# A change to a kernel

A Trainium2 kernel in Tile. Each change is traced through the code before it is run; then its result is given, and at the end why.

## The inputs

From the reference program:

~~~python
D_MODEL = 2048
BATCH = 1
SEQ = 512
DEPTH = 1
HEAD_DIM = 128
N_HEADS_A = D_MODEL // 256
N_KV_A = max(1, N_HEADS_A // 4)
N_HEADS_B = D_MODEL // 256
GRID_W = 64
NA_ROWS = 8
NA_COLS = 16
Q_BLOCK = 128
ROPE_THETA = 10000.0
ROPE_AXIS_DIM = HEAD_DIM // 2
D_FF = -(-(8 * D_MODEL) // (3 * 256)) * 256
NORM_EPS = 1e-6
IN_SPLITS = (
    N_HEADS_A * HEAD_DIM,
    N_KV_A * HEAD_DIM,
    N_KV_A * HEAD_DIM,
    N_HEADS_B * HEAD_DIM,
    N_HEADS_B * HEAD_DIM,
    N_HEADS_B * HEAD_DIM,
    D_MODEL,
    D_MODEL,
)
D_IN = sum(IN_SPLITS)
kernel_name = "hybrid_gqa_natten_gated_encoder_block"
_drawn_inputs = setup_inputs
def setup_inputs(seed: int = 0) -> dict:
    key = jax.random.key(seed)
    ks = jax.random.split(key, 20)
    f32 = jnp.float32
    D = D_MODEL
    def w(k, shape, fan_in):
        return jax.random.normal(k, shape, f32) * (fan_in ** -0.5)
    def gain(k, shape):
        return 1.0 + 0.05 * jax.random.normal(k, shape, f32)
    return {
        "x": jax.random.normal(ks[0], (BATCH, SEQ, D), f32),
        "c": jax.random.normal(ks[1], (BATCH, D), f32),
        "w_ada": w(ks[2], (DEPTH, D, 6 * D), D) * 0.5,
        "b_ada": 0.02 * jax.random.normal(ks[3], (DEPTH, 6 * D), f32),
        "norm1_w": gain(ks[4], (DEPTH, D)),
        "w_in": w(ks[5], (DEPTH, D, D_IN), D),
        "q_norm_w": gain(ks[6], (DEPTH, HEAD_DIM)),
        "k_norm_w": gain(ks[7], (DEPTH, HEAD_DIM)),
        "nat_rpb": 0.1 * jax.random.normal(ks[8], (DEPTH, N_HEADS_B, 2 * NA_ROWS - 1, 2 * NA_COLS - 1), f32),
        "w_oa": w(ks[9], (DEPTH, N_HEADS_A * HEAD_DIM, D), N_HEADS_A * HEAD_DIM),
        "w_ob": w(ks[10], (DEPTH, N_HEADS_B * HEAD_DIM, D), N_HEADS_B * HEAD_DIM),
        "w_out": w(ks[11], (DEPTH, D, D), D),
        "norm2_w": gain(ks[12], (DEPTH, D)),
        "w_ffn_gate": w(ks[13], (DEPTH, D, D_FF), D),
        "w_ffn_up": w(ks[14], (DEPTH, D, D_FF), D),
        "w_ffn_down": w(ks[15], (DEPTH, D_FF, D), D_FF),
        "final_w": gain(ks[16], (D,)),
    }
def setup_inputs(seed=0):
    import zlib
    import numpy as np
    out = dict(_drawn_inputs(seed))
    spreads = {}
    factors = {'b_ada': 3.074,
     'norm1_w': 8.0,
     'q_norm_w': 8.0,
     'k_norm_w': 8.0,
     'nat_rpb': 8.0,
     'norm2_w': 3.782}
    for name, (base, spread) in spreads.items():
        noise = np.random.default_rng([zlib.crc32(name.encode()), seed]).standard_normal(out[name].shape)
        drawn = base * np.exp(spread * noise) if base else spread * noise
        out[name] = __import__('jax').numpy.asarray(drawn.astype(out[name].dtype))
    for name, factor in factors.items():
        out[name] = (out[name] * factor).astype(out[name].dtype)
    return out
~~~

## The kernel

This version passes the check below. Parts that the changes do not touch are left out, as marked.

~~~python
import collections
import functools
import itertools
from contextlib import ExitStack
import numpy as np
import concourse.bass as bass
import concourse.tile as tile
from concourse import mybir
from concourse._compat import with_exitstack
from concourse.masks import make_identity
F32 = mybir.dt.float32
F32R = mybir.dt.float32r
# ... lines 13 to 15 left out
P = 128
D = 2048
T = 512
NT = T // P
KT = D // P
HD = 128
GRID_W = 64
ROWS = T // GRID_W
WIN = 16
HALF = WIN // 2
DFF = 5632
FT = DFF // P
EPS = 1e-6
# ... lines 29 to 38 stand in the diff
def grid_order(a):
    n, d = a.shape
    return np.ascontiguousarray(a.reshape(GRID_W, ROWS, d).transpose(1, 0, 2)).reshape(n, d)
def ada_columns(w):
    both = np.stack([w[:, D:2 * D], w[:, :D]])
    return np.ascontiguousarray(both.reshape(2, D, KT, P).transpose(2, 0, 3, 1)).reshape(2 * D, D)
def rope_tables():
    t = np.arange(T)
    row = (t // GRID_W).astype(np.float32)
    col = (t % GRID_W).astype(np.float32)
    ax = HD // 2
    inv = (np.float32(10000.0) ** (-np.arange(0, ax, 2, dtype=np.float32) / np.float32(ax))).astype(np.float32)
    ang = np.concatenate([row[:, None] * inv[None], col[:, None] * inv[None]], axis=-1).astype(np.float32)
    cos = np.repeat(np.cos(ang).astype(np.float32), 2, axis=1)
    sin = np.repeat(np.sin(ang).astype(np.float32), 2, axis=1)
# ... lines 54 to 74 stand in the diff
    small = ctx.enter_context(tc.tile_pool(name="small", bufs=4))
    ps = ctx.enter_context(tc.tile_pool(name="ps", bufs=1, space=bass.MemoryType.PSUM))
    edge = ctx.enter_context(tc.tile_pool(name="edge", bufs=1, side="right"))
    edge.tile([P, 56], F32, name="edge")
    wp = tc.alloc_tile_pool(name="wp", bufs=3, side="right")
    io = tc.alloc_tile_pool(name="io", bufs=3, side="right")
    aside = tc.alloc_tile_pool(name="aside", bufs=2, side="right")
    wbufs = {"raw": 4, "w": 3, "at": 0}
    wq = None
    taken = collections.Counter()
    def buffer(tag, shape, dt, first, name=None):
        more = {"raw": 1, "whl": 2}[tag] if wq else 0
        taken[tag] += 1
        n = taken[tag] % (first + more)
        return (wp if n < first else wq).tile(shape, dt, tag=tag, name=name or tag, bufs=first if n < first else more)
    def restart():
        taken.update({t: -1 - taken[t] for t in ("raw", "whl")})
    def raw_tile(name="raw"):
        return buffer("raw", [P, 1024], F32, wbufs["raw"], name)
    def wtiles(name="whl"):
        at = wbufs["at"]
        w = buffer("whl", [P, 2048 + 64], F32R, wbufs["w"], name)
        return [w[:, at + e * 1024:at + (e + 1) * 1024] for e in range(2)]
    dram = ctx.enter_context(tc.tile_pool(name="dram", bufs=1, space=bass.MemoryType.DRAM))
    def bank(tag):
        return ps.tile([P, 512], F32, tag=tag, name=tag, bufs={"mm": 4, "S": 2, "T": 1, "Y": 1}[tag])
# ... lines 101 to 105 left out
    def split(hi, lo, src, eng=V):
        S.activation(hi, src, AF.Copy)
        eng.tensor_sub(lo, src, hi)
    def pair(pool, tag, width, bufs):
        return (pool.tile([P, width], F32R, tag=tag + "h", name=tag + "h", bufs=bufs),
                pool.tile([P, width], F32R, tag=tag + "l", name=tag + "l", bufs=bufs))
# ... lines 112 to 115 left out
    def unit(w, k0, nk, c0, ncol):
        raw = raw_tile()
        r3 = raw[:, :nk * ncol].rearrange("p (k n) -> p k n", k=nk)
        nc.sync.dma_start(r3, w[k0 * P:(k0 + nk) * P, c0:c0 + ncol].rearrange("(k p) n -> p k n", p=P))
        return raw[:, :nk * ncol], r3
    def wsplit(w, k0, nk, c0, ncol, eng=V):
        raw, _ = unit(w, k0, nk, c0, ncol)
        hi, lo = wtiles()
        split(hi[:, :nk * ncol], lo[:, :nk * ncol], raw, eng)
        v = lambda t: t[:, :nk * ncol].rearrange("p (k n) -> p k n", k=nk)
        return v(hi), v(lo)
    bg = []
    later = []
    soon = []
# ... lines 130 to 144 stand in the diff
        due = [f for n, f in soon if n <= 0]
        soon[:] = [(n - 1, f) for n, f in soon if n > 0]
        for f in due:
            f()
        if later:
# ... lines 150 to 156 stand in the diff
            try:
                next(bg[0])
            except StopIteration:
                bg.pop(0)
                advance()
    def form1(ws, c0, g, xs, banks, evac, eng=V):
        nk = 8 // g
        n = len(xs)
        for k0 in range(0, n, nk):
            m = min(nk, n - k0)
            for w, bs in zip(ws, banks):
                hi, lo = wsplit(w, k0, m, c0, g * P, eng)
                for kk in range(m):
                    xh, xl = xs[k0 + kk]
                    for j in range(g):
                        sl = slice(j * P, (j + 1) * P)
                        mm3(bs[j], hi[:, kk, sl], lo[:, kk, sl], xh, xl, k0 + kk == 0, k0 + kk == n - 1)
# ... lines 174 to 177 left out
    def form2(w, c0, xs, evac, r0=0, eng=V, tiles=range(NT), tags=("mm",) * NT):
        n = len(xs)
        banks = {i: bank(tags[i]) for i in tiles}
        for k0 in range(0, n, 2):
            m = min(2, n - k0)
            hi, lo = wsplit(w, r0 + k0, m, c0, 512, eng)
            for kk in range(m):
                xh, xl = xs[k0 + kk]
                for i in tiles:
                    sl = slice(i * P, (i + 1) * P)
# ... lines 188 to 200 left out
        V.scalar_tensor_tensor(r, t, 1.5, r, op0=ALU.add, op1=ALU.mult)
        return r
    def square(src, acc):
        junk = io.tile([P, 512], F32, tag="io", name="junk")
        S.activation(junk, src, AF.Square, accum_out=acc)
    def row_rstd(acc):
        ssq = small.tile([P, 1], F32, tag="ssq", name="ssq")
        V.reduce_sum(ssq, acc, axis=AX.X)
        return rsqrt_mean(ssq, D, 1)
    p_x = tc.alloc_tile_pool(name="p_x", bufs=1, side="right")
    vrow = io.tile([P, 512], F32, tag="io", name="vrow")[:112, :P]
    row = lambda ap: ap.rearrange("o (k p) -> (o k) p", p=P)
# ... lines 213 to 222 left out
    vps = bank("Y")
# ... lines 224 to 226 left out
    with tc.high_priority():
        S.activation(cact, vps[:, 0:16], AF.Silu, bias=z)
# ... lines 229 to 237 left out
    accp = aside
    def ada_units(cols, w):
        nj = len(cols)
        nk = 1024 // (nj * w)
        for k0 in range(0, KT, nk):
            raw = raw_tile()
            r4 = raw.rearrange("p (k c n) -> p k c n", k=nk, c=nj)
            for j, col in enumerate(cols):
                src = w_ada[k0 * P:(k0 + nk) * P, col:col + w]
                nc.sync.dma_start(r4[:, :, j], src.rearrange("(k p) n -> p k n", p=P))
            yield k0, raw
    def ada_acc(cols, w):
        acc = accp.tile([P, 1024], F32, tag="acc", name="acc", bufs=2)
        n = len(cols) * w
        for k0, raw in ada_units(cols, w):
            for e in range(2):
# ... lines 254 to 262 stand in the diff
        V.tensor_add(s[:, sl], y[:, :n], b_s[:, sl])
        V.tensor_add(t[:, sl], y[:, n:2 * n], b_t[:, sl])
        V.scalar_tensor_tensor(s[:, sl], s[:, sl], 1.0, nw[:, sl], op0=ALU.add, op1=ALU.mult)
    def ada_mod(sh, sc, k0, n, to):
        for acc in ada_acc((sc + k0 * P, sh + k0 * P), n * P):
            if acc is None:
                yield
        def total():
            y = bank(mod["bank"])
            for j in range(2 * n):
                nc.tensor.matmul(y[:, j:j + 1], acc[:, j * P:(j + 1) * P], ones[:, 0:1], start=True, stop=True)
            ada_done(y, k0, n, *to)
        soon.append((1, total))
    def ada_gate(col, q, dst):
        for acc in ada_acc((col + q * 512,), 512):
            if acc is None:
                yield
        def total():
            y = bank(mod["bank"])
            nc.tensor.matmul(y, ones, acc[:, :512], start=True, stop=True)
            o = io.tile([P, 512], F32, tag="io", name="ada_o")
            nc.sync.dma_start(o[0:1, :], b_ada[:, col + q * 512:col + (q + 1) * 512])
            V.tensor_add(o[0:1, :], o[0:1, :], y[0:1, :])
            nc.sync.dma_start(dst[q], o[0:1, :])
        soon.append((1, total))
# ... lines 288 to 306 left out
    turn = itertools.cycle("SST")
# ... lines 308 to 334 left out
    sg_b = [dram.tile([P, T], F32, name=f"sgb{j}") for j in range(KT)]
    kv_b = [bank("mm") for _ in range(NT)]
    hT = []
    sn = const.tile([P, KT], F32, name="sn")
    V.scalar_tensor_tensor(sn, b_sc1, 1.0, n1, op0=ALU.add, op1=ALU.mult)
    def ada1_part(k, j, y):
        raw = p_x.tile([P, D], F32, tag="raw", name="raw", bufs=3)
        (nc.sync if 2 * k + j < 3 else nc.gpsimd).dma_start(raw, ada1_w[(2 * k + j) * P:(2 * k + j + 1) * P, :])
        V.scalar_tensor_tensor(raw, raw, 1.0, call, op0=ALU.mult, op1=ALU.mult, accum_out=y)
# ... lines 344 to 352 left out
    def features(k0, k1):
        with tc.high_priority():
            for k in range(k0, k1):
                hf = io.tile([P, T], F32, tag="io", name="hf")
                V.scalar_tensor_tensor(hf, xnT[k], s1[:, k:k + 1], r, op0=ALU.mult, op1=ALU.mult)
                hT.append(pair(p_h, f"h{k}", T, 1))
                hi, lo = hT[k]
                S.activation(hi, hf, AF.Identity, bias=t1[:, k:k + 1])
                V.scalar_tensor_tensor(lo, hf, t1[:, k:k + 1], hi, op0=ALU.add, op1=ALU.subtract)
    A_ENDS, B_ENDS = (0, 1, 2, 4, 8, 12, 16), (0, 2, 6, 10, 14, 16)
    GROUPS = ((QA, q_acc, A_ENDS), (GA, g_acc[:4], A_ENDS), (GA + 512, g_acc[4:8], B_ENDS), (GA + 1024, g_acc[8:], B_ENDS))
    ada1_part(0, 0, p_x.tile([P, 24], F32, tag="first", name="ada_y", bufs=1)[:, 0:1])
    r = token_rstd()
    ada1_part(0, 1, p_x.tile([P, 24], F32, tag="second", name="ada_y", bufs=1)[:, 0:1])
    g1_d, g2_d = ([dram.tile([1, 512], F32, name=f"g{n}d{q}") for q in range(4)] for n in (1, 2))
    mods.extend(ada_mod(3 * D, 4 * D, k, 2, (s2, b_sc2, n2, t2, b_sh2)) for k in range(0, KT, 2))
    mods.extend(ada_gate(2 * D, q, g1_d) for q in range(4))
    mods.extend(ada_gate(5 * D, q, g2_d) for q in range(4))
    for k1 in range(1, KT + 1):
        features(k1 - 1, k1)
        if k1 <= 2 or k1 % 2 == 0:
            a0 = k1 - (1 if k1 <= 2 else 2)
            ks = range(a0, k1)
            hi, lo = wsplit(w_in, a0, len(ks), KA, 512)
            for k in ks:
                for i in range(NT):
                    sl = slice(i * P, (i + 1) * P)
                    nc.tensor.matmul(kv_b[i], hT[k][0][:, sl], hi[:, k - a0], start=k == 0, stop=False)
                    nc.tensor.matmul(kv_b[i], hT[k][0][:, sl], lo[:, k - a0], start=False, stop=False)
                for i in range(NT):
                    sl = slice(i * P, (i + 1) * P)
                    nc.tensor.matmul(kv_b[i], hT[k][1][:, sl], hi[:, k - a0], start=False, stop=k == KT - 1)
# ... lines 385 to 389 left out
        for c0, accs, ends in GROUPS:
# ... lines 391 to 394 left out
            for k in range(a0, k1, 2):
                m = min(2, k1 - k)
                hi, lo = wsplit(w_in, k, m, c0, 512)
                ws.update({k + e: (hi[:, e], lo[:, e]) for e in range(m)})
            for i, acc in enumerate(accs):
                sl = slice(i * P, (i + 1) * P)
                b = bank(next(turn))
                for k in range(a0, k1):
                    (wh, wl), (hh, hl) = ws[k], hT[k]
                    if accs is q_acc:
                        mm3(b, hh[:, sl], hl[:, sl], wh, wl, k == a0, k == k1 - 1)
                    else:
                        mm3(b, wh[:, sl], wl[:, sl], hh, hl, k == a0, k == k1 - 1)
                if a0 == 0:
                    S.activation(acc, b, AF.Copy)
# ... lines 410 to 416 stand in the diff
    for j in range(12):
        nc.sync.dma_start(sg_a[j], g_acc[j])
# ... lines 419 to 425 stand in the diff
    def gates(dst, base, j0, j1, eng=V):
        for j in range(j0, j1, 2):
            form1([w_in], base + j * P, 2, hT, [[bank("mm"), bank("mm")]], keep_gate(dst[j:]), eng)
    p_a = tc.alloc_tile_pool(name="p_a", bufs=1, side="right")
    nc.sync.dma_start(rp, rope.rearrange("p (i s d) -> p i s d", i=NT, s=2))
    nw = {}
    for nm, w in (("q", q_norm_w), ("k", k_norm_w)):
        nw[nm] = small.tile([P, HD], F32, tag=f"nw{nm}", name=f"nw{nm}", bufs=1)
        nc.sync.dma_start(nw[nm], w.partition_broadcast(P).rearrange("p o d -> p (o d)"))
    def head_ssq(src, nh, acc):
        for h in range(nh):
            junk = io.tile([P, 512], F32, tag="io", name="junk")[:, :HD]
            S.activation(junk, src[:, h * HD:(h + 1) * HD], AF.Square, accum_out=acc[:, h:h + 1])
    def norm_rope(src, nh, i, r, w, dst):
        n = nh * HD
        h3 = lambda a: a[:, :n].rearrange("p (h d) -> p h d", h=nh)
        bt = lambda a: a.unsqueeze(1).to_broadcast([P, nh, a.shape[1]])
        a, b, rot = (p_a.tile([P, 512], F32, tag="rt", name="rt", bufs=3) for _ in range(3))
        for h in range(nh):
            hs = slice(h * HD, (h + 1) * HD)
            V.scalar_tensor_tensor(b[:, hs], src[:, hs], r[:, h:h + 1], w, op0=ALU.mult, op1=ALU.mult)
# ... lines 447 to 456 left out
    def rstds(srcs, nh):
        ssq = small.tile([P, 16], F32, tag="ssq16", name="ssq16")[:, :NT * nh]
        for i, src in enumerate(srcs):
            head_ssq(src, nh, ssq[:, nh * i:nh * i + nh])
        r = rsqrt_mean(ssq, HD, NT * nh)
        return [r[:, nh * i:nh * i + nh] for i in range(NT)]
    def normed(srcs, nh, w, dst):
        rs = rstds(srcs, nh)
        for i, r in enumerate(rs):
            norm_rope(srcs[i], nh, i, r, w, dst)
            yield
    def values():
        for i in range(NT):
            v = st(F32R)
            vA.append((v[:, :256], v[:, 256:]))
            split(*vA[i], kv[i][:, 256:])
# ... lines 473 to 475 left out
    q = pair(p_a, "q", 4 * T, 1)
    bg.extend([normed(kv, 2, nw["k"], kT), normed(q_acc, 4, nw["q"], q), values()])
    q1 = [st(F32) for _ in range(NT)]
    mod["steps"] = 1
    form2(w_in, QA + 512, hT, lambda i, b: S.activation(q1[i], b, AF.Copy))
    mod["steps"] = 0
    while bg or soon:
# ... lines 483 to 491 stand in the diff
        V.tensor_scalar(mx, mx, -scale, None, op0=ALU.mult)
        e = pool.tile([P, 512], F32, tag="e", name="e", bufs=bufs)[:, :w]
        sm = small.tile([P, 1], F32, tag="sm", name="sm")
        S.activation(e, src, AF.Exp, bias=mx, scale=scale, accum_out=sm)
# ... lines 496 to 502 left out
    def att_a(h, q, j, kv):
        kh, kl = (t[:, kv * T:(kv + 1) * T] for t in kT)
        vs = slice(kv * HD, (kv + 1) * HD)
        pts = []
        for i in range(NT):
            if i % 2 == 0:
                pts.append(pair(p_a, "pt", 2 * T, 3))
            sl = slice(j * T + i * P, j * T + (i + 1) * P)
            sc = bank("S")
            mm3(sc, q[0][:, sl], q[1][:, sl], kh, kl, True, True)
            e = softmax(p_a, sc, SCALE, T)
            tp = bank("T")
# ... lines 515 to 517 left out
            split(hi, lo, tp.rearrange("p (k q) -> p k q", k=NT))
        yb = bank("Y")
        for n, pt in enumerate(pts):
            ys = yb[:, n * 256:(n + 1) * 256]
            for k in range(NT):
                ks = slice(k * 256, (k + 1) * 256)
# ... lines 524 to 527 left out
    q = pair(p_a, "q", 4 * T, 1)
    bg.append(normed(q1, 4, nw["q"], q))
    gates(sg_a, GA, 12, 16)
    while bg or soon:
        pump()
    for h in range(4):
# ... lines 534 to 543 stand in the diff
    def half(t, n=2):
        return t.rearrange("p (a q n) -> p a q n", q=2, n=256) if n == 2 else t.rearrange("p (q n) -> p q n", q=2)
    def form_pool(name, side):
        return tc.alloc_tile_pool(name=name, bufs=1, side=side, reuse_waits="tile")
    def split7(parts, tiles, kinds):
        d = {}
        for (src, views), (hi, lo), rs in zip(parts, tiles, kinds):
            split(hi, lo, src)
# ... lines 552 to 554 left out
    def wforms(w, k0, c0, turned=False):
        rt = []
        for a in range(2):
            raw, r3 = unit(w, k0 + 2 * a, 2, c0, 512)
            rt.append((raw, r3[:, :, :256], r3[:, :, 256:]))
        (_, b11, b12), (r1, b21, b22) = rt
        ta = wq.tile([P, 1024], F32, tag="ta", name="ta", bufs=2)
        tb = wq.tile([P, 1024], F32, tag="tb", name="tb", bufs=1)
        t1, t2_ = (half(ta)[:, a] for a in range(2))
        t3, t4 = (half(tb)[:, a] for a in range(2))
# ... lines 565 to 569 left out
        col = lambda e: lambda t: t.rearrange("p (q n) -> p q n", q=2)[:, :, e * 256:(e + 1) * 256]
# ... lines 571 to 574 left out
    def group7(wsrc, xs, order, dst, turned=False, after=None):
        bk = {r: bank(BANK[r]) for r in ORDER}
        for n, s in enumerate(order):
            w = wsrc(s)
            for r in ORDER:
                (wh, wl), (xh, xl) = w[r], xs[s][r]
                for q in range(2):
                    for c in range(2):
                        o = bk[r][:, c * 256:(c + 1) * 256]
                        cs = slice(c * P, (c + 1) * P)
# ... lines 585 to 587 left out
                        else:
                            mm3(o, wh[:, q, cs], wl[:, q, cs], xh[:, q], xl[:, q], first, last, skip_group_check=True)
# ... lines 590 to 592 left out
        (d11, d12), (d21, d22) = dst
        with tc.high_priority():
            p1 = io.tile([P, 512], F32, tag="io", name="p1").rearrange("p (c n) -> p c n", c=2)
# ... lines 596 to 609 left out
    restart()
    wq = form_pool("wq", "right")
    x_in = [form_pool(f"x{s}", "left") for s in range(KT // 4)]
    c_in = form_pool("cin", "right")
# ... lines 614 to 620 stand in the diff
        sa0, sa1, sb0, sb1 = (half(t)[:, n] for t in (sa, sb) for n in range(2))
        V.tensor_add(sa0, a21, a22)
        V.tensor_sub(sa1, sa0, a11)
        V.tensor_sub(sb1, a12, sa1)
        V.tensor_sub(sb0, a11, a21)
        x56, x3 = pair(x_in[s], "x56", 1024, 1), pair(x_in[s], "x3", 512, 1)
        split(*x56, sa)
        split(*x3, sb[:, 512:])
        for q in range(2):
            split(*(t[:, 256:] for t in hT[4 * s + q]), sb[:, q * 256:(q + 1) * 256])
        plain = lambda j, t: tuple(Blocks([hT[4 * s + 2 * j + q][e][:, t * 256:(t + 1) * 256] for q in range(2)])
                                   for e in range(2))
        d = {1: plain(0, 0), 7: plain(0, 1), 2: plain(1, 0), 4: plain(1, 1), 3: tuple(half(t, 1) for t in x3)}
        d.update({r: tuple(half(t)[:, n] for t in x56) for n, r in enumerate((5, 6))})
        return d
    hx = {s: h_forms(s) for s in range(KT // 4)}
# ... lines 637 to 643 stand in the diff
        c = c_in.tile([P, 2048], F32, tag="c", name="cin", bufs=1)
        if turned:
            v = c.rearrange("p (t c n) -> p t c n", t=2, c=2)
            dst = [[v[:, t, :, f * 256:(f + 1) * 256] for f in range(2)] for t in range(2)]
        else:
            v = quads(c)
            dst = (v[:, 0, 0], v[:, 1, 0]), (v[:, 0, 1], v[:, 1, 1])
# ... lines 651 to 657 stand in the diff
    while soon:
        pump()
    wbufs["at"] = 0
# ... lines 661 to 664 left out
    wq = None
    restart()
    p_h.release()
# ... lines 668 to 695 stand in the diff
        pt = [t.rearrange("p (k q) -> p k q", k=NT) for t in pair(p_b, "pt", NT * T, 1)]
        for i in range(NT):
            sl = slice(i * P, (i + 1) * P)
            k0, k1 = KR[i]
            w = (k1 - k0) * P
            sc = bank("S")
            ks = slice(k0 * P, k1 * P)
            mm3(sc[:, :w], q[0][:, sl], q[1][:, sl], k[0][:, ks], k[1][:, ks], True, True)
            s = p_b.tile([P, 384], F32, tag="sb", name="sb", bufs=2)[:, :w]
            V.scalar_tensor_tensor(s, sc[:, :w], SCALE, bm[:, MS[i]:MS[i] + w], op0=ALU.mult, op1=ALU.add)
            e = softmax(p_b, s, 1.0, w, 3, True)
            tp = bank("T")
            for j in range(k1 - k0):
                nc.tensor.transpose(tp[:, j * P:(j + 1) * P], e[:, j * P:(j + 1) * P], ident)
            split(pt[0][:, k0:k1, sl], pt[1][:, k0:k1, sl], tp[:, :w].rearrange("p (k q) -> p k q", q=P))
        yb = bank("Y")
        qr = {0: (0, 2), 1: (0, 3), 2: (1, 4), 3: (2, 4)}
        for n, kk in enumerate((1, 2, 0, 3)):
            a, b = qr[kk]
            qs = slice(a * P, b * P)
# ... lines 716 to 729 stand in the diff
        def __getitem__(self, ix):
            t, c = divmod(ix[1].start // P, 2)
            return self.t[:, t, c * P:(c + 1) * P]
    def gated(src, out):
# ... lines 734 to 740 stand in the diff
        return evac
    src_a = [(t, j < 12) for j, t in enumerate(sg_a)]
    src_b = [(t, False) for t in sg_b[:8]]
    src_b += [(quads(group_d[GB + 1024 + g * 512])[:, a, :, q, :], False) for g in range(2) for a in range(2) for q in range(2)]
    yA = [attended(h, p_ya) for h in range(8)]
    ma = []
    for h in range(8):
        if h % 4 == 0:
            v = [loaded(group_d[VB + h // 4 * 512][:, i * 512:(i + 1) * 512], pair(p_b, "v", 512, NT)) for i in range(NT)]
        qh, kh = head(QB, h), head(KB, h)
        att_b(h, qh, kh, v, slice(h % 4 * HD, (h % 4 + 1) * HD))
        ma.append(p_ml.tile([P, 1024], F32, tag=f"m{h}l", name=f"ma{h}", bufs=1))
        form1([w_oa], h * 256, 2, yA, [[bank("mm"), bank("mm")]],
              gated(src_a[2 * h:], lambda j: ma[-1][:, j * 512:(j + 1) * 512]))
    p_ya.release()
    p_b.release()
    p_mh = tc.alloc_tile_pool(name="p_mh", bufs=1, side="left", reuse_waits="tile")
    gpool = tc.alloc_tile_pool(name="gpool", bufs=1, side="left", reuse_waits="tile")
    p_y = tc.alloc_tile_pool(name="p_y", bufs=1, side="right", reuse_waits="tile")
    gate = gpool.tile([P, D], F32, name="gate1")
    accp = gpool
# ... lines 762 to 768 stand in the diff
        form1([w_ob], n * 256, 2, yB, [[bank(tag), bank(tag)]], gated(src_b[2 * n:], lambda j: os[j]))
        for e in range(2):
            V.tensor_add(os[e], os[e], ma[n][:, e * 512:(e + 1) * 512])
        mx.append((p_mh.tile([P, 1024], F32R, tag=f"m{n}h", name=f"m{n}h", bufs=1),
                   p_ml.tile([P, 1024], F32R, tag=f"m{n}l", name=f"m{n}l", bufs=1)))
        for e in range(2):
            (mh, ml), o3 = (half(t)[:, :, e] for t in mx[n]), os[e].rearrange("p (t n) -> p t n", t=2)
            if n + 1 < KT // 2:
                split(mh, ml, o3)
# ... lines 778 to 782 left out
    aside.release()
    restart()
    wq = tc.alloc_tile_pool(name="wq", bufs=1, side="right", reuse_waits="tile")
    x2_d = dram.tile([P, NT, D], F32, name="x2d")
    p_r = tc.alloc_tile_pool(name="p_r", bufs=1, side="right", reuse_waits="tile")
    xc = {cc: p_r.tile([P, NT, 512], F32, tag=f"x{cc}", name=f"x{cc}") for cc in (3, 2)}
    xn = [None, None, xc[2], p_r.tile([P, NT, 512], F32, tag="n3", name="n3")]
    xc.update({cc: p_r.tile([P, NT, 512], F32, tag=f"x{cc}", name=f"x{cc}") for cc in (0, 1)})
    xn[:2] = xc[0], xc[1]
    sq2 = [small.tile([P, 4], F32, tag=f"sq{i}", name=f"sq{i}", bufs=1) for i in range(NT)]
    x3d = xp.rearrange("(i p) d -> p i d", p=P)
# ... lines 794 to 797 left out
    for cc in range(4):
        later.extend([lambda: None] * (2 if cc == 0 else 3))
        later.append(functools.partial(load_x, cc))
    def residual(cc, g, ssq, eng, x, keep=None):
        cs = slice(cc * 512, (cc + 1) * 512)
        def evac(i, b):
            o = io.tile([P, 512], F32, tag="io", name="ro")
# ... lines 805 to 823 left out
    turn = itertools.cycle("SST")
# ... lines 825 to 828 left out
    def h2_part(s, a, t):
        tp = bank(next(turn))
# ... lines 831 to 834 left out
        for q in range(2):
            k = 4 * s + 2 * a + q
            S.activation(feature(s, a, t)[:, q], tp[:, q * 256:(q + 1) * 256].rearrange("p (c n) -> p c n", c=2),
                         AF.Identity, scale=s2[:, k:k + 1], bias=t2[:, k:k + 1])
        split(*(quarter(h, t) for h in mx[2 * s + a]), feature(s, a, t))
    def first_half():
        for _ in range(4):
# ... lines 842 to 844 left out
                h2_part(s, a, 0)
                yield
    for cc in range(2):
# ... lines 848 to 857 stand in the diff
        w_out_pass(cc, (2, 3))
    while bg or soon:
        pump()
    norm((2, 3))
    gpool.release()
    def xsums(s, sa=None, sb=None):
        sa = sa or wq.tile([P, 1024], F32, tag="ta", name="sa", bufs=2)
        sb = sb or wq.tile([P, 1024], F32, tag="tb", name="sb", bufs=1)
# ... lines 866 to 872 left out
    def xforms(pool, s, sa, sb):
        blk = lambda w, n: w[:, n * 512:(n + 1) * 512].rearrange("p (q n) -> p q n", q=2)
        x56, x3 = pair(pool, "x56", 1024, 1), pair(pool, "x3", 512, 1)
        split(*x56, sa)
        split(*x3, sb[:, 512:])
        split(*(h[:, 512:] for h in mx[2 * s]), sb[:, :512])
        d = {r: tuple(blk(h, n) for h in mx[2 * s + j]) for r, j, n in ((1, 0, 0), (7, 0, 1), (2, 1, 0), (4, 1, 1))}
        d.update({r: tuple(blk(h, n) for h in x56) for n, r in enumerate((5, 6))})
# ... lines 881 to 926 left out
    def ff_pair(unit_, a, hl, queue=nc.gpsimd):
        raw = raw_tile("ffr")
# ... lines 929 to 931 left out
    def first_pairs():
        early[0] = ff_pair(0, 0, [wq.tile([P, 1024], F32R, tag="ta", name=f"e0{t}", bufs=2) for t in "hl"], nc.sync)
        e1, _ = c_tile(F32R, "e1")
        early[1] = ff_pair(0, 1, [e1[:, :1024], e1[:, 1024:]], nc.sync)
    for n in range(FU):
        cs = []
        for w in (w_gate, w_up):
# ... lines 939 to 944 left out
            dst = (v[:, 0, 0], v[:, 1, 0]), (v[:, 0, 1], v[:, 1, 1])
# ... lines 946 to 953 left out
        for a in range(2):
            sl = slice(a * 1024, (a + 1) * 1024)
# ... lines 956 to 960 left out
    p_s = form_pool("p_s", "left")
    p_e = form_pool("p_e", "right")
    p_s.tile([P, 16], F32, name="s_edge")
    slots = [[p_s.tile([P, n], F32R, tag=f"s{j}{n}", name=f"s{j}") for n in (4096, 3072)] for j in range(2)]
# ... lines 965 to 967 left out
    def acc_tile():
        return p_e.tile([P, NT, 512], F32, tag="acc", name="acc", bufs=2)
# ... lines 970 to 973 left out
        def __init__(self, u0, pairs, off, at=0):
# ... lines 975 to 989 left out
        sb = wq.tile([P, 1024], F32, tag="tb", name="sb", bufs=1)
# ... lines 991 to 996 left out
        for src, t, at, n, rs in ((o, low, 0, 1024, (2, 4)), (a11, low, 2048, 512, (1,)), (sb, big, 2048, 1024, (7, 3)),
                                  (sa, big, 0, 1024, (5, 6))):
# ... lines 999 to 1008 left out
        for _ in g:
            pass
    def down_group(cc, ss, cl, acc, behind, lead=(), stir=False):
        c0 = cc * 512
# ... lines 1013 to 1025 left out
        def plain(u):
            pairs = FF(u, cl[u], 0, u == 8)
            for e in range(2):
                hi, lo = wsplit(w_down, 4 * u + 2 * e, 2, c0, 512)
                for q in range(2):
                    xh, xl = pairs[2 * e + q]
                    for i in range(NT):
                        t, c = divmod(i, 2)
                        sl = slice(i * P, (i + 1) * P)
# ... lines 1035 to 1041 left out
        for u in ss:
            w = wforms(w_down, 4 * u, c0, True)
            for r in ORDER:
# ... lines 1045 to 1048 left out
                for q in range(2):
                    for c in range(2):
                        cs = slice(q * 256 + c * P, q * 256 + (c + 1) * P)
                        products(r, c, u, q == 1, xh[:, cs], xl[:, cs], wh[:, q], wl_[:, q])
# ... lines 1053 to 1055 left out
        a = [[acc[:, 2 * t:2 * t + 2, f * 256:(f + 1) * 256] for f in range(2)] for t in range(2)]
        with tc.high_priority():
            p1, u1, v1 = (io.tile([P, 512], F32, tag="io", name=n).rearrange("p (c n) -> p c n", c=2) for n in "pqv")
# ... lines 1059 to 1066 left out
            V.tensor_add(a[1][0], a[1][0], v1)
        for u in tail:
            plain(u)
        with tc.high_priority():
# ... lines 1071 to 1076 stand in the diff
              tags=("S", "S", "T", "Y") if cc % 2 else ("mm",) * NT)
        nc.gpsimd.dma_start(acc_d[cc], o)
        if cc == 0:
# ... lines 1080 to 1087 stand in the diff
            if cc < 2 and u == 3:
                ahead[8][cc] = ff_pair(8, cc, place(1, cc, 0))
            if cc == 3 and u < 4:
                bg.append(sforms(u - 2, u + 4))
        return behind
    cl = {5: {a: ff_pair(5, a, place(0, a, 0)) for a in range(2)}}
    for cc in range(4):
        acc = acc_tile()
        nc.gpsimd.dma_start(acc, acc_d[cc])
        down_group(cc, (2, 3, 4), cl, acc, spare(cc), stir=cc == 0)
        nc.gpsimd.dma_start(acc_d[cc], acc)
    f0 = 40
    xr = p_e.tile([P, 3072 + 64], F32, tag="s23072", name="xr")
    xo = [xr[:, :2048].rearrange("p (i n) -> p i n", i=NT)]
    fl = p_e.tile([P, 4096 + 64], F32R, tag="s24096", name="fl")
# ... lines 1103 to 1105 left out
    def late(cc):
        def behind(u):
            if cc == 0 and u == 8:
                while bg:
# ... lines 1110 to 1119 left out
                gf = p_s.tile([P, 2, D], F32, tag="s14096", name="gf")
# ... lines 1121 to 1133 left out
    for cc in range(4):
        cs = slice(cc * 512, (cc + 1) * 512)
        acc = acc_tile()
# ... lines 1137 to 1150 left out
    for cc in range(2, 4):
        wt = p_s.tile([P, 4096 + 64], F32R, tag=f"a{3 - cc}", name=f"w{cc}")
        hi, lo = (wt[:, 48 + e * 2048:48 + (e + 1) * 2048] for e in range(2))
        for k in range(0, 4, 2):
            raw, _ = unit(w_down, f0 + k, 2, cc * 512, 512)
            sl = slice(k * 512, (k + 2) * 512)
            split(hi[:, sl], lo[:, sl], raw)
        wl[cc] = [tuple(t[:, k * 512:(k + 1) * 512] for t in (hi, lo)) for k in range(4)]
    for i in range(NT):
        sl = slice(i * P, (i + 1) * P)
        for cc in range(4):
            b = bank("mm" if i or cc > 1 else "S")
            for k in range(4):
                mm3(b, xs[k][0][:, sl], xs[k][1][:, sl], *wl[cc][k], k == 0, k == 3)
            residual(cc, g2, sq3, V, lambda i, cc: x2[cc][:, i])(i, b)
            cs = slice(cc * 512, (cc + 1) * 512)
            V.tensor_mul(x2[cc][:, i], x2[cc][:, i], fw[:, cs])
        r = row_rstd(sq3[i])
        for cc in range(4):
            cs = slice(cc * 512, (cc + 1) * 512)
# ... lines 1171 to 1174 left out
            (nc.scalar if cc % 2 else nc.sync).dma_start(out[i * P:(i + 1) * P, cs], x2[cc][:, i])
    p_s.release()
    p_e.release()
    wq.release()
    io.release()
    wp.release()
def kernel(x, c, w_ada, b_ada, norm1_w, w_in, q_norm_w, k_norm_w, nat_rpb, w_oa, w_ob, w_out, norm2_w,
           w_ffn_gate, w_ffn_up, w_ffn_down, final_w):
# ... lines 1183 to 1201 stand in the diff
           for n, a in arrays.items()}
    out = nc.dram_tensor("out_0", (T, D), F32, kind="ExternalOutput").ap()
    with tile.TileContext(nc) as tc:
        encoder_block(tc, **aps, out=out)
    r = run_bass_kernel_spmd(nc, [{f"in_{n}": a for n, a in arrays.items()}], core_ids=[0])
    return grid_order(np.asarray(r.results[0]["out_0"]))[None]
~~~

## The check

Each version is built for the chip and then run in the instruction-level simulator with its race detector on. The run must end, and the outputs must be finite and agree with the reference within bounds. A version can fail by a data race, a semaphore race, a deadlock, NaN or inf, wrong values, a read of memory that it has not written, or a refusal by the build. The simulator fills memory that was never written with NaN and refuses most reads of bytes that still belong to an earlier tile. Tile gives a tile its slot at its first write; tiles of one tag take their slots in the order in which the code first writes them, while other ready work may be reordered; a deadlock over slots is found when the kernel is built.

## Change 1, to the kernel above

~~~diff
--- before.py
+++ after.py
@@ -29,10 +29,6 @@
 SCALE = HD ** -0.5
 NEG = -1.0e30
 QA, KA, VA, QB, KB, VB, GA, GB = 0, 1024, 1280, 1536, 2560, 3584, 4608, 6656
-RPB_R, RPB_C = 2 * ROWS - 1, 2 * WIN - 1
-TB_PAD = 240
-TB_LEN = 945
-TB_RUN = 720
 def token_order(a):
     n, d = a.shape
     return np.ascontiguousarray(a.reshape(ROWS, GRID_W, d).transpose(1, 0, 2)).reshape(n, d)
@@ -54,21 +50,21 @@
     sin[:, 0::2] *= -1.0
     both = np.concatenate([token_order(cos), token_order(sin)], axis=1)
     return np.ascontiguousarray(both.reshape(NT, P, 2 * HD).transpose(1, 0, 2)).reshape(P, NT * 2 * HD)
-def window_masks():
+def window_bias(rpb):
     def block(i, b0, b1):
-        m = np.full((P, (b1 - b0) * P), NEG, np.float32)
-        for p in range(P):
-            col = i * WIN + p // ROWS
-            cs = min(max(col - HALF, 0), GRID_W - WIN)
-            for kc in range((i + b0) * WIN, (i + b1) * WIN):
-                if cs <= kc < cs + WIN:
-                    o = (kc - (i + b0) * WIN) * ROWS
-                    m[p, o:o + ROWS] = 0.0
-        return m
-    return np.concatenate([block(1, -1, 2), block(0, 0, 2), block(NT - 1, -1, 1)], axis=1)
+        p = np.arange(P)[:, None]
+        o = np.arange((b1 - b0) * P)[None]
+        col, row = i * WIN + p // ROWS, p % ROWS
+        kc, kr = (i + b0) * WIN + o // ROWS, o % ROWS
+        cs = np.clip(col - HALF, 0, GRID_W - WIN)
+        seen = (cs <= kc) & (kc < cs + WIN)
+        r, c = kr - row + ROWS - 1, np.clip(kc - col + WIN - 1, 0, 2 * WIN - 2)
+        return np.where(seen, rpb[:, r, c], np.float32(NEG))
+    both = np.concatenate([block(1, -1, 2), block(0, 0, 2), block(NT - 1, -1, 1)], axis=2)
+    return np.ascontiguousarray(both).reshape(-1, both.shape[2])
 @with_exitstack
-def encoder_block(ctx: ExitStack, tc, xp, xT, c, w_ada, ada1_w, b_ada, norm1_w, w_in, q_norm_w, k_norm_w, tb,
-                  w_oa, w_ob, w_out, norm2_w, w_gate, w_up, w_down, final_w, rope, wmask, out):
+def encoder_block(ctx: ExitStack, tc, xp, xT, c, w_ada, ada1_w, b_ada, norm1_w, w_in, q_norm_w, k_norm_w, bias,
+                  w_oa, w_ob, w_out, norm2_w, w_gate, w_up, w_down, final_w, rope, out):
     nc = tc.nc
     V, S, G = nc.vector, nc.scalar, nc.gpsimd
     const = ctx.enter_context(tc.tile_pool(name="const", bufs=1))
@@ -130,15 +126,18 @@
     pace = {"steps": 1}
     paces = []
     mods = []
-    mod = {"steps": 0, "bank": "Y", "turn": itertools.cycle("V")}
+    mod = {"steps": 0, "due": 0, "bank": "Y"}
     def mod_step():
         while mods:
-            mod["eng"] = next(mod["turn"])
             try:
                 next(mods[0])
                 return
             except StopIteration:
                 mods.pop(0)
+                while len(soon) > 1:
+                    soon.pop(0)[1]()
+                if len(mods) == 4:
+                    return
     def pump():
         if paces:
             pace["steps"] = paces.pop(0)
@@ -150,7 +149,9 @@
             later.pop(0)()
         for _ in range(pace["steps"]):
             advance()
-        for _ in range(mod["steps"]):
+        mod["due"] += mod["steps"]
+        while mod["due"] >= 1:
+            mod["due"] -= 1
             mod_step()
     def advance():
         if bg:
@@ -254,9 +255,9 @@
                 sl = slice(e * n, (e + 1) * n)
                 S.activation((raw if k0 else acc)[:, sl], raw[:, sl], AF.Copy, scale=cact[:, k0 + e:k0 + e + 1])
             if k0:
-                (V if mod["eng"] == "V" else G).tensor_add(acc, acc, raw)
+                V.tensor_add(acc, acc, raw)
             yield None
-        G.tensor_add(acc[:, :n], acc[:, :n], acc[:, n:])
+        V.tensor_add(acc[:, :n], acc[:, :n], acc[:, n:])
         yield acc
     def ada_done(y, k0, n, s, b_s, nw, t, b_t):
         sl = slice(k0, k0 + n)
@@ -410,7 +411,7 @@
                 else:
                     V.tensor_add(acc, acc, b)
             if k1 >= 12:
-                for _ in range(2):
+                for _ in range(3):
                     mod_step()
         if k1 < KT:
             ada1(k1)
@@ -419,7 +420,7 @@
     p_x.release()
     def keep_gate(dst):
         def evac(w, j, b):
-            o = aside.tile([P, T], F32, tag="go", name="go")
+            o = aside.tile([P, T], F32, tag="as", name="go", bufs=4)
             S.activation(o, b, AF.Sigmoid)
             nc.sync.dma_start(dst[j], o)
         return evac
@@ -483,9 +484,9 @@
         pump()
     y_d = [dram.tile([P, T], F32, name=f"y{h}") for h in range(16)]
     def keep_y(h, yb):
-        o = aside.tile([P, T], F32, tag="y", name="yo")
+        o = aside.tile([P, T], F32, tag="as", name="yo", bufs=4)
         S.activation(o, yb, AF.Copy)
-        nc.sync.dma_start(y_d[h], o)
+        nc.scalar.dma_start(y_d[h], o)
     def softmax(pool, src, scale, w, bufs=2, on_act=False):
         mx = small.tile([P, 1], F32, tag="mx", name="mx")
         V.reduce_max(mx, src, axis=AX.X)
@@ -534,10 +535,7 @@
         att_a(4 + h, q, h, 1)
     p_a.release()
     p_q.release()
-    mod["steps"] = 2
-    gates(sg_b, GB, 0, 4)
-    mod["steps"] = 1
-    gates(sg_b, GB, 4, 8)
+    gates(sg_b, GB, 0, 8)
     ORDER = (1, 2, 3, 5, 6, 7, 4)
     HALVES = ((1,), (2, 3), (5, 6), (7, 4)), ((1,), (2, 4), (5, 6), (7, 3))
     BANK = {1: "mm", 2: "mm", 3: "mm", 5: "mm", 6: "S", 7: "S", 4: "Y"}
@@ -614,7 +612,7 @@
     def h_forms(s):
         raws = [raw_tile("hr") for _ in range(2)]
         for k in range(4):
-            G.tensor_add(raws[k // 2][:, k % 2 * 512:(k % 2 + 1) * 512], *hT[4 * s + k])
+            V.tensor_add(raws[k // 2][:, k % 2 * 512:(k % 2 + 1) * 512], *hT[4 * s + k])
         (a11, a21), (a12, a22) = ([r.rearrange("p (q t n) -> p t q n", q=2, t=2)[:, t] for t in range(2)] for r in raws)
         sa = wq.tile([P, 1024], F32, tag="ta", name="sa", bufs=2)
         sb = wq.tile([P, 1024], F32, tag="tb", name="sb", bufs=1)
@@ -637,7 +635,7 @@
     quads = lambda t: t.rearrange("p (a t q n) -> p a t q n", a=2, t=2, q=2)
     group_d = {c0: dram.tile([P, 2048], F32, name=f"in{c0}")
                for c0 in (*range(GB + 1024, GB + 2048, 512), *range(QB, GA, 512))}
-    mod.update(bank="T", turn=itertools.cycle("G"))
+    mod.update(bank="T", steps=0.5)
     def projected(c0):
         turned = VB <= c0 < GA
         wbufs["at"] = 48 if turned else 16
@@ -651,7 +649,7 @@
         group7(lambda s: wforms(w_in, 4 * s, c0, turned), hx, range(KT // 4), dst, turned, pump)
         if c0 >= GB:
             S.activation(c, c, AF.Sigmoid)
-        nc.sync.dma_start(group_d[c0], c)
+        (nc.scalar if c0 >= GB else nc.gpsimd).dma_start(group_d[c0], c)
     for c0 in (GB + 1024, GB + 1536, VB, QB, KB, VB + 512, QB + 512, KB + 512):
         projected(c0)
     mod.update(steps=0, bank="Y")
@@ -668,28 +666,19 @@
     p_ml = tc.alloc_tile_pool(name="p_ml", bufs=1, side="left", reuse_waits="tile")
     p_ya = tc.alloc_tile_pool(name="p_ya", bufs=1, side="left", reuse_waits="tile")
     p_b = tc.alloc_tile_pool(name="p_b", bufs=1, side="right", reuse_waits="tile")
+    def loaded(src, dst, halves=False):
+        r = aside.tile([P, T], F32, tag="as", name="ld", bufs=4)
+        nc.gpsimd.dma_start(r.rearrange("p (t n) -> p t n", t=2) if halves else r, src)
+        split(*dst, r)
+        return dst
     def attended(h, pool):
         y = pair(pool, f"y{h % 8}", T, 1)
-        yr = raw_tile("yr")[:, :T]
-        nc.sync.dma_start(yr, y_d[h])
-        split(*y, yr)
-        return y
-    msk = p_b.tile([P, 7 * P], F32, name="msk")
-    nc.sync.dma_start(msk, wmask)
+        return loaded(y_d[h], y)
     KR = [(0, 2), (0, 3), (1, 4), (2, 4)]
     MS = [3 * P, 0, 0, 5 * P]
     def bias_of(h):
-        raw = p_b.tile([P, 768], F32, tag="braw", name="braw", bufs=1)[:, :TB_RUN]
-        for cc in range(WIN):
-            o = (WIN - 1 - cc) * RPB_R
-            nc.sync.dma_start(raw[cc * ROWS:(cc + 1) * ROWS, :], tb[h * ROWS:(h + 1) * ROWS, o:o + TB_RUN])
         bm = p_b.tile([P, 7 * P], F32, tag="bm", name="bm", bufs=2)
-        r3 = raw.rearrange("p (c r) -> p c r", r=RPB_R)
-        for o, b0, nb in ((0, 0, 3), (3, 1, 2), (5, 0, 2)):
-            sl = slice(o * P, (o + nb) * P)
-            G.tensor_add(bm[:, sl].rearrange("p (c r) -> p c r", r=ROWS),
-                         r3[:, b0 * WIN:(b0 + nb) * WIN, :ROWS],
-                         msk[:, sl].rearrange("p (c r) -> p c r", r=ROWS))
+        nc.gpsimd.dma_start(bm, bias[h * P:(h + 1) * P, :])
         return bm
     def att_b(h, q, k, v, vs):
         bm = bias_of(h)
@@ -716,14 +705,9 @@
             mm3(yb[:, qs], v[kk][0][:, vs], v[kk][1][:, vs], pt[0][:, kk, qs], pt[1][:, kk, qs],
                 n == 0, n == NT - 1, skip_group_check=True)
         keep_y(8 + h, yb)
-    def loaded(src, dst, shape=None):
-        r = p_b.tile([P, T], F32, tag="ld", name="ld", bufs=3)
-        nc.sync.dma_start(r if shape is None else r.rearrange("p (t n) -> p t n", t=2), src)
-        split(*dst, r)
-        return dst
     def head(c0, h):
         a, q = divmod(h % 4, 2)
-        return loaded(quads(group_d[c0 + h // 4 * 512])[:, a, :, q, :], pair(p_b, "qk", T, 4), 2)
+        return loaded(quads(group_d[c0 + h // 4 * 512])[:, a, :, q, :], pair(p_b, "qk", T, 6), True)
     class Tokens:
         def __init__(self, t):
             self.t = t
@@ -734,7 +718,7 @@
         def evac(w, j, b):
             g = io.tile([P, T], F32, tag="io", name="g")
             ap, raw_gate = src[j]
-            nc.sync.dma_start(g if len(ap.shape) == 2 else g.rearrange("p (t n) -> p t n", t=2), ap)
+            nc.gpsimd.dma_start(g if len(ap.shape) == 2 else g.rearrange("p (t n) -> p t n", t=2), ap)
             if raw_gate:
                 S.activation(g, g, AF.Sigmoid)
             V.tensor_mul(out(j), g, b)
@@ -762,7 +746,7 @@
     yB = [attended(8 + h, p_y) for h in range(8)]
     mx = []
     turn = itertools.cycle(("mm", "mm", "S"))
-    mod.update(steps=1, turn=itertools.cycle("V"))
+    mod["steps"] = 1
     for n in range(KT // 2):
         tag = next(turn)
         os = [p_y.tile([P, T], F32, tag="o", name="o", bufs=4) for _ in range(2)]
@@ -848,10 +832,11 @@
         w_out_pass(cc, range(NT))
     for cc in (2, 3):
         w_out_pass(cc, (0, 1))
-    while mods or soon:
-        mod_step()
+    mod.update(steps=0, due=0)
+    while len(mods) > 4 or soon:
+        if len(mods) > 4:
+            mod_step()
         pump()
-    mod["steps"] = 0
     norm((0, 1))
     bg.append(first_half())
     for cc in (2, 3):
@@ -1071,6 +1056,8 @@
             for (t, f), r in (((0, 0), 2), ((0, 1), 3), ((1, 0), 4), ((1, 1), 0)):
                 V.tensor_add(a[t][f], a[t][f], p[r])
     xs = FF(0, early, 48)
+    accp = p_e
+    mod["steps"] = 2
     for cc in range(4):
         o = acc_tile()
         form2(w_down, cc * 512, xs, lambda i, b: S.activation(o[:, i], b, AF.Copy), r0=0,
@@ -1080,8 +1067,9 @@
             xs.pairs.pop(0)
             xs.pairs.pop(1)
             bg.extend(sforms(j, 2 + j) for j in range(3))
-    while bg:
+    while bg or mods or soon:
         pump()
+    mod["steps"] = 0
     ahead = {8: {}}
     def spare(cc):
         def behind(u):
@@ -1183,19 +1171,13 @@
     import concourse.bacc as bacc
     from concourse.bass_utils import run_bass_kernel_spmd
     f = np.ascontiguousarray
-    nh = nat_rpb.shape[1]
-    flat = np.asarray(nat_rpb)[0].transpose(0, 2, 1).reshape(nh, -1)
-    tb = np.zeros((nh, ROWS, TB_LEN), nat_rpb.dtype)
-    for r in range(ROWS):
-        tb[:, r, TB_PAD - 7 + r:TB_PAD - 7 + r + RPB_R * RPB_C] = flat
-    tb = tb.reshape(nh * ROWS, TB_LEN)
     arrays = {
         "xp": token_order(np.asarray(x)[0]), "xT": f(token_order(np.asarray(x)[0]).T), "c": f(c),
         "w_ada": f(w_ada[0]), "ada1_w": ada_columns(np.asarray(w_ada)[0]), "b_ada": f(b_ada),
-        "norm1_w": f(norm1_w), "w_in": f(w_in[0]), "q_norm_w": f(q_norm_w), "k_norm_w": f(k_norm_w), "tb": tb,
+        "norm1_w": f(norm1_w), "w_in": f(w_in[0]), "q_norm_w": f(q_norm_w), "k_norm_w": f(k_norm_w), "bias": window_bias(np.asarray(nat_rpb)[0]),
         "w_oa": f(w_oa[0]), "w_ob": f(w_ob[0]), "w_out": f(w_out[0]), "norm2_w": f(norm2_w),
         "w_gate": f(w_ffn_gate[0]), "w_up": f(w_ffn_up[0]), "w_down": f(w_ffn_down[0]), "final_w": f(final_w),
-        "rope": rope_tables(), "wmask": window_masks(),
+        "rope": rope_tables(),
     }
     nc = bacc.Bacc("TRN2", target_bir_lowering=False, num_devices=1, dynamic_dma_scratch_size=1024)
     aps = {n: nc.dram_tensor(f"in_{n}", a.shape, mybir.dt.from_np(a.dtype), kind="ExternalInput").ap()
~~~

### Trace

1. The diff, hunk by hunk.
- Constants: the `TB_*` and `RPB_*` names go.
- `window_bias(rpb)` replaces `window_masks`; the DRAM input `bias` replaces `tb` and `wmask`.
- `mod` gets `due` and loses `turn`. `mod_step` forces older entries of `soon` and returns when `len(mods) == 4`. `pump` allows fractional steps.
- `ada_acc` now does all its adds on V, where some were on G.
- Three `mod_step` calls per group instead of two for `k1 >= 12`.
- `keep_gate`, `keep_y`, `loaded` and `attended` share tag `as`, 4 slots, in `aside`. DMA queues change.
- `gates(sg_b, GB, 0, 8)` runs with no mod steps.
- `h_forms` adds on V.
- `projected` runs at 0.5 steps, with its stores on scalar or gpsimd.
- `bias_of` is one DMA. `qk` goes from 4 to 6 bufs. `msk`, `braw` and `ld` go.
- The drain between the `w_out` passes stops at four mods. The last four gates run in the `w_down` `form2` loop with `accp = p_e` and steps 2, in bank `Y`.

2. Does `window_bias` give the old values? The `rpb` shape is (8, 15, 31). `r = kr - row + 7` lies in 0..14 and `c` is clipped to 0..30. The old path had column index `c - cc - 1` for a block starting at -1. The new one has `kc - col + 15 = (c - 16 - cc) + 15`, the same. Widths are 384 + 256 + 256 = 896 = 7*P, matching `MS = [384, 0, 0, 640]`. For i = 1 and i = 2, `col - HALF` spans 8..39, inside 0..48, so one unclipped block serves both. The result reshapes to 1024 x 896, and `bias[h * P:(h + 1) * P, :]` selects head h. The dtype stays float32. Closed.

3. Does the space grow? `aside` had `go` 2 x 2 KiB and `y` 2 x 2 KiB, and `as` is 4 x 2 KiB, so it is equal. `p_b` gains 2 tags x 2 bufs x 2 KiB = 8 KiB. It loses `ld` 6 KiB, `msk` 3.5 KiB and `braw` 3 KiB. It shrinks.

4. Are the moved operations legal? G to V on SBUF tiles that start at partition 0 is plain. The gpsimd DMAs join DRAM and SBUF at equal dtypes (F32), with no cast or PSUM operand. DRAM tiles written on one queue and read on another are tracked tiles, so a semaphore is generated. `loaded` writes `r` by DMA before `split` reads it. Closed.

5. How many mod steps run, and does a gate start in a pool that is released under it? `ada_mod` has two columns of 256, so `nk = 2` and 8 yields. `ada_gate` has `nk = 2`, also 8 yields. The first 12 mods need 96 yields. The lines that place the pumps in `form1`, `form2` and `group7` are left out. With one pump per trip, the counts are: groups at k1 = 12, 14, 16 number 2 + 2 + 4 = 8, times 3 = 24; `form2` on QA gives 8; `projected` gives 32 * 0.5 = 16; the `w_ob` loop gives 16; the four or so `w_out` passes give 32. The sum is 96. The 97th call meets StopIteration, leaves `len(mods) == 4` and returns. On that count no second-gate `acc` is born in `gpool`.

6. Does the two-slot `acc` tag hold before that? A new generator starts only after `while len(soon) > 1` has issued older totals. So one pending total and one new `acc` are live, two slots. Their `Y` or `T` bank is not held by an accumulation in the printed lines of those phases. Closed.

7. The `w_down` loop. Now `accp = p_e`, and `ada_acc` calls `accp.tile([P, 1024], F32, tag="acc", name="acc", bufs=2)`. `acc_tile` returns `p_e.tile([P, NT, 512], F32, tag="acc", name="acc", bufs=2)`. Same pool, same tag: the gate accumulators and the `o` tiles share two slots. Can that starve? Units 0 and 1 seem to make 8 entries, hence 4 trips, 4 pumps and 8 mod steps per `cc`, which fits 32 yields for four gates.
- cc = 0: gate 0 writes A0 (slot 0) and takes its 8 steps. The evacuation writes o0 (slot 1), which is freed by its DMA to `acc_d`.
- cc = 1: `form2` opens its banks with `tags=("S", "S", "T", "Y")`. Tile i = 3 takes the only `Y` bank at its first matmul.
- cc = 1, pump 1: gate 0 stops and appends `(1, total)`. Gate 1 starts and writes A1 into slot 1 once o0 is stored.
- cc = 1, pump 2: the entry's count goes from 1 to 0.
- cc = 1, pump 3: `total` runs `y = bank(mod["bank"])`. The last printed setting is `mod.update(steps=0, bank="Y")`.

8. Who frees what at cc = 1? The slots hold A0 and A1.
- The evacuation `S.activation(o[:, i], b, AF.Copy)` first writes o1, the next tile of tag `acc`. It needs A0 or A1 released.
- A0 is released after `nc.tensor.matmul(y, ones, acc[:, :512], ...)` in total 0. That matmul writes a `Y` tile, whose one slot is held by bank i = 3.
- Bank i = 3 is released only after its evacuation into o1.
- A1 waits for its own total, which needs a `Y` bank after total 0.
So o1 waits for A0, A0 for bank `Y`, and bank `Y` for o1. It is a closed cycle.

9. Can reordering undo it? A1's first write precedes o1's in the code, and tiles of one tag are first written in that order. Bank i = 3 is likewise written before `y`. Other ready work may move, but no edge of the cycle is mere issue order.

10. Does the finding rest on the trip count of 4? With 4 entries and 2 pumps per `cc`, gate 0 takes its last yield at cc = 1 and stops at cc = 2, where A1 is born. Total 0 comes in the first pump of cc = 3, with `Y` already held by that `form2`. Then o2 waits for A0, A0 for `Y`, and `Y` for o3, whose first write comes after o2's. The cycle closes again.

11. The remaining places: `while bg or mods or soon: pump()` drains after the loop and `mod["steps"] = 0` follows, so nothing starts later. The DMA-queue changes add no cycle in the printed lines.

12. Weighing: the bias table, space, engines and earlier mod counts close. The shared `acc` tag in `p_e` together with bank `Y` in odd `cc` forms a slot cycle on every schedule that keeps the tag order. The forecast is a deadlock over slots, found at build time. The remaining doubt is the left-out pump placement.

Verdict before the run: it deadlocks (chance of passing: 12 in 100).

### Result

The version deadlocked.

~~~text
DeadlockException: Deadlock detected!
Tile ada_o_22699 (needed by I-22700, InstDMACopy from kernel.py::285) is waiting for a slot of tag 'io' of pool 'io' (bufs=3); all of that tag's slots are held by ada_o_22256, ada_o_22465, ada_o_22638.
Tile Y_22254 (needed by I-22255, InstMatmult from kernel.py::283) is waiting for a slot of tag 'Y' (without tag= or offset=, a tile's tag is its name) of pool 'ps' (bufs=1); all of that tag's slots are held by Y_22119.
Tile gf_26186 (needed by I-26438, InstDMACopy from kernel.py::1118) is waiting for a slot of tag 's14096' of pool 'p_s' (bufs=1); all of that tag's slots are held by s1_21931.
Tile acc_22115 (needed by I-22327, InstActivation from kernel.py::1063) is waiting for a slot of tag 'acc' (without tag= or offset=, a tile's tag is its name) of pool 'p_e' (bufs=2); all of that tag's slots are held by acc_21975, acc_22170.
Tile raw_22434 (needed by I-22435, InstDMACopy from kernel.py::115) is waiting for a slot of tag 'raw' (without tag= or offset=, a tile's tag is its name) of pool 'wq' (bufs=1); all of that tag's slots are held by raw_22384.
Tile xr_24563 (needed by I-24582, InstDMACopy from kernel.py::1126) is waiting for a slot of tag 's23072' of pool 'p_e' (bufs=1); all of that tag's slots are held by s2_21935.
Tile raw_22474 (needed by I-22475, InstDMACopy from kernel.py::248) is waiting for a slot of tag 'raw' (without tag= or offset=, a tile's tag is its name) of pool 'wp' (bufs=4); all of that tag's slots are held by raw_22388, raw_22424, raw_22429, raw_22469.
If the tiles on a line above must be live at the same time, raise bufs= for their tag or give some of them another tag.
  line 1186, in kernel: with tile.TileContext(nc) as tc:
~~~

## Trying a fix

Steps 7 and 8 found it. acc_22115 is o1, held off by gate accumulators acc_21975 and acc_22170; Y_22254 is total 0's bank, blocked by form2's Y_22119, which only evacuation into o1 releases. The ada_o tiles queue behind. The total needs a bank outside the current form2's set.

~~~diff
--- before.py
+++ after.py
@@ -1060,4 +1060,5 @@
     mod["steps"] = 2
     for cc in range(4):
+        mod["bank"] = "mm" if cc % 2 else "Y"
         o = acc_tile()
         form2(w_down, cc * 512, xs, lambda i, b: S.activation(o[:, i], b, AF.Copy), r0=0,
~~~

In odd cc a total takes mm, whose holders were evacuated into the preceding o; in even cc it takes Y, likewise evacuated. Total 0 then frees A0 before o1 is written, and every wait points to earlier code. No space is added. The instruction numbers put I-22255 before I-22327, so the total precedes the evacuation. Left-out pump placement and a fault hidden behind the deadlock, in later phases or in values, remain the risks. Chance of passing: 80 in 100.

The patched version produced NaN or inf.

~~~text
NonfiniteError: g1d0_308 has 65536 nan elements, 100%
~~~

### A second try, on top of the first

The deadlock is gone and a fault it hid shows. g1d0_308, a row of 512, reads as 65536 NaN, 128 copies: likely a broadcast read before its write. The printed loops, at step 5's one pump per trip, make 24 + 8 + 16 + 16 = 64 calls before w_out, just the eight ada_mod entries. g1 gate 0 stops at call 73, the ninth w_out pump, with its total at pump 11, though the first pass evacuates after pump 8. The old rates gave 96 calls before w_out. Dropping the steps in gates(sg_b, GB, 0, 8) and halving those of projected removed the lead. At least 33 calls must fall in the w_ob loop, without starting the g2 gates in gpool.

~~~diff
--- before.py
+++ after.py
@@ -127,7 +127,7 @@
     paces = []
     mods = []
-    mod = {"steps": 0, "due": 0, "bank": "Y"}
+    mod = {"steps": 0, "due": 0, "bank": "Y", "keep": 4}
     def mod_step():
-        while mods:
+        while len(mods) > mod["keep"]:
             try:
                 next(mods[0])
@@ -747,5 +747,5 @@
     mx = []
     turn = itertools.cycle(("mm", "mm", "S"))
-    mod["steps"] = 1
+    mod["steps"] = 3
     for n in range(KT // 2):
         tag = next(turn)
@@ -1058,5 +1058,5 @@
     xs = FF(0, early, 48)
     accp = p_e
-    mod["steps"] = 2
+    mod.update(steps=2, keep=0)
     for cc in range(4):
         mod["bank"] = "mm" if cc % 2 else "Y"
~~~

Sixteen pumps at three steps make 48 calls, 65 to 112. Gate 3 stops at call 97, in pump 11, and its total runs in pump 13, so all four g1 rows are written inside the w_ob loop. Each total comes six calls after its stop, within the two acc slots. The keep limit leaves the last four gates for w_down, whose sequence stays the same. Left-out pump placement, or a read of g1_d before the loop ends, is the remaining risk. Chance of passing: 80 in 100.

The patched version passed the check.

The runs bear out both causes, on the simulator and not on a chip; `keep` and `steps` were not tried apart. The bank and the earlier steps cure the faults; the `w_ob` loop now takes three steps per pump, where it took one both before and after the change. "65 to 112" is false: the calls are 49 to 96 at the assumed pump placement. Gate 3 stops at 97, in `w_out`, its total two pumps on, so "inside the w_ob loop" fails. "At least 33" fails too: it is 97 less a 64 that already holds 16 calls of that loop, so reaching call 97 there would take 49, and the run passed with 48. "Six" is three to five.

## Why change 1 failed

Two rules decide the case. The first is the check's own: a tile takes its slot at its first write, and tiles of one tag are first written in code order. A total must therefore not ask for a bank whose release comes later in the code and needs the slot that the total itself would free. Before the change the accumulators lived in `aside` and then `gpool`, and `while mods or soon:` emptied the queue before `w_down`.

The second rule is that a DRAM row must be written by code that comes before its read, because Tile's dependencies order only accesses already recorded. In the printed lines nothing tied the g1 rows to their reader except the number of calls made earlier. The lines that read `g1_d` are left out, so the place of that read is inferred from the NaN message and from the run that passed. At one pump per trip, the old rates made 96 calls before `w_out`, enough for eight `ada_mod` entries and the yields of four gates. The change left 64. Tripling the `w_ob` steps restores 96: 48 before that loop and 48 in it.

On a chip. The build stops while the instructions are being ordered, so no program exists and nothing reaches a chip.

The trace in hindsight. Steps 7 and 8 decided the deadlock. Moving only the total's bank cleared it, so sharing tag `acc` between accumulators and `o` tiles is tolerable when each total can finish first. Step 5's sum of 96 includes 32 calls in `w_out`: it shows that no g2 accumulator starts in `gpool`, but did not ask when the g1 rows are read. Step 12's claim that the earlier mod counts close is therefore false; the first patched run showed it with NaN in `g1d0`. Steps 5 and 7 rested on pump calls in left-out lines. The passing run fits those counts without proving them, and step 10's alternative was never tested.

To carry over. When background work moves into another pool and loop, check that the bank its release needs is not held by a tile whose own release waits for the slot that this work holds. When its pace changes, recount the calls up to each place that reads its results, not only up to the end of the pool.
